# A change to a kernel

A Trainium2 kernel in Tile. Each change is traced through the code before it is run; then its result is given, and at the end why.

## The inputs

From the reference program:

~~~python
D_MODEL = 2048
BATCH = 1
SEQ = 512
DEPTH = 1
DEC_BATCH = 8
DEC_SEQ = 1
PAST_LEN = 4096
PAGE_SIZE = 128
N_META = 16
HEAD_DIM = 64
ATTN_WIDTH = D_MODEL // 2
N_HEADS = ATTN_WIDTH // HEAD_DIM
N_KV_HEADS = N_HEADS // 4
GQA_GROUP = N_HEADS // N_KV_HEADS
WINDOW = 128
BLOCK = 128
ROT_DIM = HEAD_DIM // 4
ROPE_THETA = 500000.0
POOL_WIDTH = D_MODEL - ATTN_WIDTH
POOL_WINDOWS = (2, 4, 8, 16)
N_POOL_GROUPS = len(POOL_WINDOWS)
POOL_GROUP_WIDTH = POOL_WIDTH // N_POOL_GROUPS
POOL_HIST = max(POOL_WINDOWS) - 1
Q_COLS = N_HEADS * HEAD_DIM
KV_COLS = N_KV_HEADS * HEAD_DIM
IN_COLS = Q_COLS + 2 * KV_COLS + POOL_WIDTH
D_FF = ((-(-8 * D_MODEL // 3)) + 255) // 256 * 256
DEEPNORM_ALPHA = (2.0 * DEPTH) ** 0.25
DEEPNORM_BETA = (8.0 * DEPTH) ** -0.25
LN_EPS = 1e-5
NEG_INF = -1e30
kernel_name = "hymba_swa_sink_multiscale_pool_deepnorm_step"
_drawn_inputs = setup_inputs
def setup_inputs(seed: int = 0) -> dict:
    key = jax.random.key(seed)
    ks = jax.random.split(key, 24)
    f32 = jnp.float32
    nrm = lambda k, shape, s: jax.random.normal(k, shape, f32) * s
    w_keep = min(WINDOW, PAST_LEN)
    return {
        "x_prompt": nrm(ks[0], (BATCH, SEQ, D_MODEL), 1.0),
        "x_sample": nrm(ks[1], (DEC_BATCH, DEC_SEQ, D_MODEL), 1.0),
        "cache_k": nrm(ks[2], (DEPTH, DEC_BATCH, w_keep, N_KV_HEADS, HEAD_DIM), 1.0),
        "cache_v": nrm(ks[3], (DEPTH, DEC_BATCH, w_keep, N_KV_HEADS, HEAD_DIM), 1.0),
        "state_pool": nrm(ks[4], (DEPTH, DEC_BATCH, POOL_HIST, POOL_WIDTH), 1.0),
        "meta_tokens": nrm(ks[5], (N_META, D_MODEL), 1.0),
        "ln_in_g": 1.0 + nrm(ks[6], (D_MODEL,), 0.02),
        "ln_in_b": nrm(ks[7], (D_MODEL,), 0.02),
        "w_in": nrm(ks[8], (DEPTH, D_MODEL, IN_COLS), D_MODEL ** -0.5),
        "b_in": nrm(ks[9], (DEPTH, IN_COLS), 0.02),
        "attn_sinks": nrm(ks[10], (DEPTH, N_HEADS), 1.0),
        "w_pool": nrm(ks[11], (DEPTH, N_POOL_GROUPS, POOL_GROUP_WIDTH, POOL_GROUP_WIDTH), POOL_GROUP_WIDTH ** -0.5),
        "pool_scale": 1.0 + nrm(ks[12], (DEPTH, POOL_WIDTH), 0.1),
        "w_o": nrm(ks[13], (DEPTH, D_MODEL, D_MODEL), D_MODEL ** -0.5 * DEEPNORM_BETA),
        "ln1_g": 1.0 + nrm(ks[14], (DEPTH, D_MODEL), 0.02),
        "ln1_b": nrm(ks[15], (DEPTH, D_MODEL), 0.02),
        "w_gate": nrm(ks[16], (DEPTH, D_MODEL, D_FF), D_MODEL ** -0.5),
        "w_up": nrm(ks[17], (DEPTH, D_MODEL, D_FF), D_MODEL ** -0.5),
        "w_down": nrm(ks[18], (DEPTH, D_FF, D_MODEL), D_FF ** -0.5 * DEEPNORM_BETA),
        "ln2_g": 1.0 + nrm(ks[19], (DEPTH, D_MODEL), 0.02),
        "ln2_b": nrm(ks[20], (DEPTH, D_MODEL), 0.02),
    }
def setup_inputs(seed=0):
    import zlib
    import numpy as np
    out = dict(_drawn_inputs(seed))
    spreads = {}
    factors = {'ln_in_g': 2.668,
     'ln_in_b': 2.691,
     'b_in': 7.407,
     'attn_sinks': 8.0,
     'ln1_g': 2.672,
     'ln2_g': 8.497,
     'ln2_b': 8.366,
     'ln1_b': 6.041}
    for name, (base, spread) in spreads.items():
        noise = np.random.default_rng([zlib.crc32(name.encode()), seed]).standard_normal(out[name].shape)
        drawn = base * np.exp(spread * noise) if base else spread * noise
        out[name] = __import__('jax').numpy.asarray(drawn.astype(out[name].dtype))
    for name, factor in factors.items():
        out[name] = (out[name] * factor).astype(out[name].dtype)
    return out
~~~

## The kernel

This version passes the check below. Parts that the changes do not touch are left out, as marked.

~~~python
from contextlib import ExitStack, contextmanager, nullcontext
from itertools import chain
import concourse.bass as bass
import concourse.tile as tile
from concourse import mybir
from concourse._compat import with_exitstack
F32 = mybir.dt.float32
F32R = mybir.dt.float32r
AF = mybir.ActivationFunctionType
ALU = mybir.AluOpType
AX = mybir.AxisListType
P = 128
D = 2048
KT = D // P
SEQ = 512
META = 16
NS = 8
C_ALL = META + NS + SEQ
# ... lines 19 to 21 left out
HN = NTOK // 2
XN = META + HN
XH = [slice(0, XN), slice(XN, C_ALL)]
HEAD_A = [0, 1, 2, 3, 8, 9, 10, 11]
WIN = 128
POOLH = 15
F_TILES = 44
NPAIR = F_TILES // 2
CH = 11
NCH = F_TILES // CH
ALPHA = 2.0 ** 0.25
EPS = 1e-5
NEG = -1e30
WPRIO = 400
NFILL = 8
NF = 5
NKEEP = 2
# ... lines 39 to 45 stand in the diff
NG = 56
NZ = 16
FRW, RRW, MDW = 18960, 24368, 9880
WIDTH = {"pts": 512, "wh": 512, "wl": 512}
PG, PB, PBIAS, PSC, PG1, PB1, PSINK, PSS, NPAR = 0, 16, 32, 52, 60, 76, 92, 108, 110
CC, CS, CM1, CM0, CIND, NCST = 0, 536, 1072, 1328, 1480, 1482
NB0 = C_P + P
SWAP = [i + 8 if i < 8 else i - 8 if i < 16 else i for i in range(32)]
HALF = [slice(0, HN), slice(HN, NTOK)]
KP = 5
WINO = [range(5), range(6, 11), range(11, 16), range(17, 22)]
PLAIN = {5: ((0, 10), (1, 0)), 16: ((2, 10), (3, 0))}
DHALF = [slice(0, NS + 256), slice(NS + 256, NTOK)]
@with_exitstack
def hybrid_step(ctx, tc, xin, w_in, w_o, w_g, w_u, w_d, w_pool, par_d, cst_d, ident_d, ln2gb, kct_d, vc_d, hist_d,
                ck_d, cv_d, sp_d, yp, ys, nkp, nvp, npp, nks, nvs, nps):
# ... lines 62 to 91 left out
        def tile(self, shape, dt, tag=None, name="", bufs=1, at=None):
            n = 1
            for d in shape[1:]:
                n *= d
            tag = tag or name
            if tag not in self.rings:
                self.ring(tag, max(n, WIDTH.get(tag, 0)), dt, bufs)
            slots, w, i = ring = self.rings[tag]
            assert n <= w and bufs == len(slots), (tag, name, n, w, bufs)
            ring[2] += 1
            reg, a = slots[i % bufs if at is None else at]
            t = reg.t[:shape[0], a:a + n]
            if len(shape) > 2:
                names = "abcd"[:len(shape) - 1]
                t = t.rearrange(f"p ({' '.join(names)}) -> p {' '.join(names)}", **dict(zip(names, shape[1:])))
            return t
# ... lines 108 to 118 left out
    bufs = {"raw": NRAW, "row": 16}
    par = cp.tile([P, NPAR], F32, name="par")
    onesd = cp.tile([P, P], F32, name="onesd")
    nc.gpsimd.memset(onesd, 1.0 / D)
    ident = cp.tile([P, P], F32, name="ident")
    h_d = dp.tile([KT, P, NTOK], F32, name="h_d")
    h1_d = dp.tile([KT, P, NTOK], F32, name="h1_d")
# ... lines 126 to 131 left out
    def step(*engines):
        block = nc.cur_bb.bb
        last = block.instructions[-1]
        yield
        code = block.instructions
        start = next(k for k in reversed(range(len(code))) if code[k] is last) + 1
        new = {}
        for i in code[start:]:
            if i.engine in [e.engine for e in engines]:
                new.setdefault(i.engine, []).append(i)
                for j in behind.get(i.engine, ()):
                    tc.add_manual_dep(i, j, mybir.DependencyInfo(mybir.DependencyClass.NoSync,
                                                                 mybir.DependencyReason.DATA), reason="step")
        behind.update({e: [i.name for i in v][-12:] for e, v in new.items()})
# ... lines 146 to 150 left out
    def split(s, name, lo=None):
        wh, wl = [sp[0].tile(list(s.shape), F32R, tag=t, bufs=sp[1]) for t in ("wh", "wl")]
        with tc.high_priority(prio[0]):
            nc.scalar.copy(wh, s)
# ... lines 155 to 168 left out
    def full_block(src, name, out, hi, lo, low=None, apart=False, side=None, between=None):
        def mm(w, g, js):
            for kk in range(4):
                k = g * 4 + kk
                sl = slice(kk * P, (kk + 1) * P)
                products([out[j] for j in js], w[0][:, sl], w[1][:, sl], [hi(k)[j] for j in js], [lo(k)[j] for j in js],
                         k == 0, k == KT - 1)
                if side is not None:
                    next(side)
# ... lines 178 to 190 left out
    def rstd_of(pool, var, n, name):
        w = var.shape[-1]
        if w < HN:
            ve, r, t = [pool.tile([P, NS], F32, tag=f"rs{i}", name=f"rs{i}_{name}", bufs=3)[:n, :w] for i in range(3)]
        else:
            ve, r, t = [pool.tile([P, HN], F32, tag="r" if i == 1 else "t", bufs=1 if i == 1 else NT) for i in range(3)]
        nc.vector.tensor_scalar(ve, var, EPS, None, op0=ALU.add)
        nc.scalar.activation(t, ve, AF.Sqrt)
        nc.vector.reciprocal(r, t)
        nc.vector.tensor_mul(t, r, r)
        nc.vector.tensor_mul(t, t, ve)
        nc.vector.tensor_scalar(t, t, -0.5, 1.5, op0=ALU.mult, op1=ALU.add)
# ... lines 203 to 206 left out
                pool.tile([P, 2], F32, tag="ln_mv", name=f"mv_{name}", bufs=3))
    def stats_end(pool, st, mv, n, name):
        nc.vector.bn_aggr(mv[:n], st[:n].rearrange("p a b -> p (a b)"))
        return mv[:n, 0:1], rstd_of(pool, mv[:n, 1:2], n, name)
    mixf = {}
    with ExitStack() as sa:
        act, pa, px = Pool(rr), Pool(mid, fr, rr), Pool(mid)
        ps = sa.enter_context(tc.tile_pool(name="psA", bufs=4, space=PS))
        def mm_tile(name):
            return ps.tile([P, 512], F32, tag="mm", name=name, bufs=2)
        def aux_tile(shape, tag, name, bufs):
            return ps.tile(shape, F32, tag=tag, name=name, bufs=bufs)
        def zt_tile(name, n=C_ALL):
# ... lines 220 to 229 stand in the diff
                eng.dma_start(xt[i][c], xin[r0:r0 + n, c * 512:(c + 1) * 512])
        kvr, kvw = {}, {}
        def load_kvw(g, eng=nc.sync):
            for i2 in range(2):
# ... lines 234 to 252 stand in the diff
                st[i] = pa.tile([P, 4, 6], F32, tag="ln_st", name=f"st{i}", bufs=3)
# ... lines 254 to 275 stand in the diff
            with step(nc.scalar):
                nc.scalar.activation(t, var, AF.Sqrt, bias=eps)
            with step(nc.vector):
                nc.vector.tensor_scalar(ve, var, EPS, -0.5, op0=ALU.add, op1=ALU.mult)
            return ve, r, t, nmr
        def normalisers(h, ve, r, t, nmr):
            with step(nc.vector):
                nc.vector.reciprocal(r, t)
                nc.vector.tensor_mul(t, r, ve)
                nc.vector.tensor_mul(t, t, r)
                nc.vector.scalar_tensor_tensor(r, t, 1.5, r, op0=ALU.add, op1=ALU.mult)
                nc.vector.scalar_tensor_tensor(nmr, mv[h][:, :r.shape[-1], 0], -1.0, r, op0=ALU.mult, op1=ALU.mult)
            def f(s, i, eng):
                n = s.shape[0]
                if eng is nc.scalar:
                    nc.scalar.activation(s, s, AF.Identity, scale=r[:n, i:i + 1], bias=nmr[:n, i:i + 1])
                else:
                    eng.tensor_scalar(s, s, mv[h][:n, i, 0:1], r[:n, i:i + 1], op0=ALU.subtract, op1=ALU.mult)
            return f
        xw = [x.stop - x.start for x in XH]
        xhi = [act.tile([P, KT, xw[h]], F32R, name=f"xhi{h}") for h in range(2)]
        xlo = [act.tile([P, KT, xw[h]], F32R, name=f"xlo{h}") for h in range(2)]
        last, tps, norm = [], {}, {}
        def x_turn(h, c):
            n = xw[h]
# ... lines 301 to 326 stand in the diff
        fills = {(0, 2): ([(2, 0)], [(2, 1)]), (0, 3): ([(2, 2)], [(2, 3)]),
                 (0, 4): ([(3, 0)], [(3, 1)]), (0, 5): ([(3, 2)], [(3, 3)])}
        def fill(h, k2, i):
            for x in fills.get((h, k2), ((), ()))[i]:
                with step(dve):
                    stats(*x)
# ... lines 333 to 339 stand in the diff
            fill(h, k2, 1)
            x_keep(h, k2, y)
        def norm_rows(n):
# ... lines 343 to 359 stand in the diff
            fill(h, k2, 1)
            x_keep(h, k2, y)
        def in_block(i, name, c0=0, apart=False, side=None):
            halves, cs = (0, 1), (slice(c0, xw[0]), slice(0, xw[1]))
            out = [mm_tile(f"mm_{name}_{h}")[:, cs[h]] for h in halves]
            full_block(w_in[i], name, out, lambda k: [xhi[h][:, k, cs[h]] for h in halves],
                       lambda k: [xlo[h][:, k, cs[h]] for h in halves], apart=apart, side=side)
            return out
        def rope(z, dst, name, c0=0):
            zs = zt_tile(f"zs_{name}")[:, c0:]
            z = z[:, c0:]
            nc.vector.stream_shuffle(zs, z, SWAP)
            nc.vector.tensor_mul(zs, zs, rs[:, c0:])
            nc.vector.tensor_mul(z, z, rc[:, c0:])
            nc.vector.tensor_add(dst[:, c0:], z, zs)
        kT = pa.tile([P, 2, C_ALL], F32, name="kT")
        vtm = pa.tile([P, 5, 256], F32, name="vtm")
        vsT = pa.tile([P, 2, NS], F32, name="vsT")
        zkv = [pa.tile([P, C_ALL], F32, tag=("u", "q")[i // 2], name=f"zkv{i}", bufs=2 + i // 2) for i in range(4)]
        def weight_cast(g, i):
# ... lines 380 to 382 left out
            with step(act_):
                nc.scalar.copy(w[0], x)
            return w, x
        def weight_rest(w, x):
            with step(dve):
                nc.vector.tensor_sub(w[1], x, w[0].bitcast(F32))
        def kv_weights(g, blocks):
            for i in blocks:
                weight_rest(*weight_cast(g, i))
        def kv_mm(h, k2):
            for k in (2 * k2, 2 * k2 + 1):
                sl = slice(k % 4 * P, (k % 4 + 1) * P)
                for i in range(4):
                    wh, wl = kvw[k // 4][i]
                    products([out[i]], wh[:, sl], wl[:, sl], [xhi[h][:, k, :]], [xlo[h][:, k, :]], k == 0, k == KT - 1)
        def kv_banks(h):
# ... lines 399 to 407 stand in the diff
                else:
                    aggregate(i)
        x = root(0)
        w = [weight_cast(0, 0)]
        norm[0] = normalisers(0, *x)
        load_kvw(1)
# ... lines 414 to 428 stand in the diff
            x_rest(0, ks, y[:, ks])
            if k == 0:
# ... lines 431 to 436 stand in the diff
                x_odd(h, 2 * g + 1, n)
                with step(pe):
                    kv_mm(h, 2 * g)
                if n < 8:
                    with step(pe):
                        x_turn(n // 4, n % 4)
                    if n < 7:
                        load_kvw((n + 1) % 4)
                    kvw.pop(n % 4, None)
                    kv_weights(n % 4, range(3))
                    if n == 3:
                        for i in (2, 3):
                            with step(dve):
# ... lines 450 to 452 left out
                    if n == 3:
                        norm[1] = normalisers(1, *x)
# ... lines 455 to 458 left out
            with step(*three):
                for i in range(4):
                    if i % 2:
                        nc.vector.tensor_scalar(zkv[i][:, XH[h]], out[i], par[:, PBIAS + i:PBIAS + i + 1], None,
                                                op0=ALU.add)
                    else:
                        nc.scalar.activation(zkv[i][:, XH[h]], out[i], AF.Identity, bias=par[:, PBIAS + i:PBIAS + i + 1])
                if h == 0:
                    out = kv_banks(1)
        cst = pa.tile([P, NCST], F32, name="cst")
        rc, rs = cst[:, CC:CC + C_ALL], cst[:, CS:CS + C_ALL]
        with tc.issue_after(last[-1]):
            nc.sync.dma_start(cst, cst_d)
        px.close()
        sp[0].close()
        sp[:] = [Pool(rr), WA]
        ko = pa.tile([P, 256], F32, tag="pts", name="ko", bufs=4)
        kvs = pa.tile([P, 2, 256], F32, tag="pts", name="kvs", bufs=4)[:NS]
        prio[0] = WPRIO
        for i in range(2):
            fs = slice(i * P, (i + 1) * P)
            rope(zkv[i], kT[:, i, :], f"k{i}")
            tp = aux_tile([P, 512], "pt", f"tpk{i}", 1)
            nc.tensor.transpose(tp[:, 0:P], kT[:, i, C_ALL - P:C_ALL], ident)
            nc.tensor.transpose(tp[:NS, P:2 * P], kT[:, i, C_S:C_P], ident)
            nc.scalar.copy(ko[:, fs], tp[:, 0:P])
            nc.scalar.copy(kvs[:, 0, fs], tp[:NS, P:2 * P])
        for i in range(2):
            z = zkv[2 + i]
            fs = slice(i * P, (i + 1) * P)
            nc.vector.tensor_copy(vsT[:, i, :], z[:, C_S:C_P])
            tp = aux_tile([P, 512], "pt", f"tpv{i}", 1)
            for c in range(4):
                nc.tensor.transpose(tp[:, c * P:(c + 1) * P], z[:, C_P + c * P:C_P + (c + 1) * P], ident)
            nc.scalar.copy(vtm[:, 0:4, fs], tp.rearrange("p (c f) -> p c f", c=4))
            tq = aux_tile([P, 512], "o", f"tqv{i}", 1)
            nc.tensor.transpose(tq[:META, 0:P], z[:, 0:META], ident)
            nc.tensor.transpose(tq[:NS, P:2 * P], z[:, C_S:C_P], ident)
            nc.scalar.copy(vtm[:META, 4, fs], tq[:META, 0:P])
            nc.scalar.copy(kvs[:, 1, fs], tq[:NS, P:2 * P])
# ... lines 499 to 506 left out
        qd = pa.tile([P, 2, 8, NS], F32, name="qd")
        nc.gpsimd.memset(qd, 0.0)
        def q_block(t):
            out = in_block(4 + t, f"q{t}", META)
            z = zt_tile(f"zq{t}")
            for h, o in enumerate(out):
                nc.vector.tensor_scalar(z[:, (slice(META, XN), XH[1])[h]], o, par[:, PBIAS + 4 + t:PBIAS + 5 + t], 0.125,
                                        op0=ALU.add, op1=ALU.mult)
            q = pa.tile([P, C_ALL], F32, tag="q", name=f"q{t}", bufs=3)
            rope(z, q, f"q{t}", META)
            for j in range(2):
                h = slice(64 * j, 64 * j + 64)
# ... lines 519 to 521 left out
        def att_scores(t, q):
            kt = t // 4
            sc = [[aux_tile([P, 2, 256], "sc", f"sc{t}_{bh}_{j}", 4) for j in range(2)] for bh in range(2)]
            for b in range(4):
                n, k0 = (NB0, 0) if b == 0 else (256, C_P + P * (b - 1))
                for j in range(2):
                    r = slice(64 * j, 64 * j + 64)
# ... lines 529 to 531 left out
        def att_softmax(t, sc):
            soft[t] = []
            sink = [par[:, PSINK + HEAD_A[t] + 4 * j:PSINK + HEAD_A[t] + 4 * j + 1] for j in range(2)]
            for bh in range(2):
                s = pa.tile([P, 2, 2, 256], F32, tag="s", name=f"s{t}_{bh}", bufs=2)
                st = pa.tile([P, 4, 2, 2], F32, tag="sst", name=f"sst{t}_{bh}", bufs=2)
                mx, nm, den, es = st[:, 0], st[:, 1], st[:, 2], st[:, 3]
                for bb in range(2):
                    n = NB0 if bh == 0 and bb == 0 else 256
                    mask = cst[:, CM0:CM0 + NB0] if n == NB0 else cst[:, CM1:CM1 + 256]
                    for j in range(2):
                        nc.vector.tensor_tensor_reduce(out=s[:, bb, j, :n], in0=sc[bh][j][:, bb, :n], in1=mask,
                                                       scale=1.0, scalar=NEG, op0=ALU.add, op1=ALU.max,
                                                       accum_out=mx[:, j, bb:bb + 1])
                for j in range(2):
                    nc.vector.tensor_scalar(nm[:, j], mx[:, j], sink[j], -1.0, op0=ALU.max, op1=ALU.mult)
                for bb in range(2):
                    n = NB0 if bh == 0 and bb == 0 else 256
                    for j in range(2):
                        nc.scalar.activation(s[:, bb, j, :n], s[:, bb, j, :n], AF.Exp, bias=nm[:, j, bb:bb + 1],
                                             accum_out=den[:, j, bb:bb + 1])
                for j in range(2):
                    nc.scalar.activation(es[:, j], nm[:, j], AF.Exp, bias=sink[j])
                nc.vector.tensor_add(den, den, es)
                nc.vector.reciprocal(den, den)
                for bb in range(2):
                    n = NB0 if bh == 0 and bb == 0 else 256
                    for j in range(2):
                        nc.vector.tensor_scalar(s[:, bb, j, :n], s[:, bb, j, :n], den[:, j, bb:bb + 1], None,
                                                op0=ALU.mult)
                soft[t].append(s)
        def att_turn(t):
            pts[t] = []
            for b in range(4):
                s, bb = soft[t][b // 2], b % 2
                tp = aux_tile([P, 2, 2, P], "sc", f"tp{t}_{b}", 4)
                pt = pa.tile([P, 2, 2, P], F32, tag="pts", name=f"pts{t}_{b}", bufs=4)
                if b == 0:
                    for j in range(2):
                        nc.tensor.transpose(tp[:META, 0, j, :], s[:, 0, j, 0:META], ident)
                        nc.tensor.transpose(tp[:, 1, j, :], s[:, 0, j, C_P:C_P + P], ident)
                    nc.scalar.copy(pt[:META, 0], tp[:META, 0])
                    nc.scalar.copy(pt[:, 1], tp[:, 1])
                else:
                    for j in range(2):
                        for c in range(2):
                            nc.tensor.transpose(tp[:, c, j, :], s[:, bb, j, c * P:(c + 1) * P], ident)
                    nc.scalar.copy(pt, tp)
# ... lines 580 to 590 left out
        def u_block(ub, apart=False, side=None):
            w = 2 << (ub // 2)
            hist = pa.tile([P, NS, POOLH], F32, tag="hist", name=f"hist{ub}", bufs=2)
# ... lines 594 to 596 left out
            u = pa.tile([P, C_ALL], F32, tag="u", name=f"u{ub}", bufs=2)
            bias = par[:, PBIAS + 12 + ub:PBIAS + 13 + ub]
            cur = [u] + [zt_tile(f"ws{ub}_{i}") for i in range(ub // 2 + 1)]
            if apart:
                d = pa.tile([P, NTOK], F32, name=f"d{ub}")
            else:
                d = zt_tile(f"d{ub}")
            dh = pa.tile([P, NTOK], F32R, tag="dh", name=f"dh{ub}", bufs=3)
            dl = pa.tile([P, NTOK], F32R, tag="dl", name=f"dl{ub}", bufs=3)
            dd[ub] = dh, dl
            for h, (c0, c1) in enumerate(((C_P, XN), (XN, C_ALL)) if apart else ((C_P, C_ALL),)):
                if h == 0:
                    nc.vector.tensor_scalar(u[:, NS:C_P], out[0][:, 0:META], bias, None, op0=ALU.add)
                    nc.vector.tensor_scalar(u[:, 0:NS], out[0][:, C_S:C_P], bias, None, op0=ALU.add)
                    nc.vector.tensor_scalar(u[:, C_P:XN], out[0][:, C_P:XN], bias, None, op0=ALU.add)
                if c1 == C_ALL:
                    nc.vector.tensor_scalar(u[:, XN:C_ALL], out[1], bias, None, op0=ALU.add)
# ... lines 614 to 617 left out
                nc.vector.scalar_tensor_tensor(d[:, c0 - META:c1 - META], cur[-1][:, c0:c1], 1.0 / w, u[:, c0:c1],
                                               op0=ALU.mult, op1=ALU.subtract)
                if h == 0:
                    hs = pa.tile([P, NS], F32, tag="hs", name=f"hs{ub}", bufs=2)
                    nc.vector.tensor_reduce(out=hs, in_=hist[:, :, POOLH + 1 - w:POOLH], op=ALU.add, axis=AX.X)
                    nc.vector.tensor_add(hs, hs, u[:, 0:NS])
                    nc.vector.scalar_tensor_tensor(d[:, 0:NS], hs, 1.0 / w, u[:, 0:NS], op0=ALU.mult, op1=ALU.subtract)
                ds = slice(c0 - META if h else 0, c1 - META)
                nc.scalar.copy(dh[:, ds], d[:, ds])
                nc.vector.tensor_sub(dl[:, ds], d[:, ds], dh[:, ds].bitcast(F32))
                if c1 < C_ALL:
                    yield
            yield
            tp = aux_tile([P, 512], "pt", f"tpu{ub}", 1)
            nc.tensor.transpose(tp[:POOLH, 0:P], u[:, C_ALL - POOLH:C_ALL], ident)
            nc.tensor.transpose(tp[:NS, P:2 * P], u[:, 0:NS], ident)
            uo = pa.tile([P, 2, P], F32, tag="uo", name=f"uo{ub}", bufs=1)
            nc.scalar.copy(uo[:POOLH, 0], tp[:POOLH, 0:P])
            nc.scalar.copy(uo[:NS, 1], tp[:NS, P:2 * P])
            us = slice(ub * P, (ub + 1) * P)
# ... lines 638 to 641 left out
        def pool_group(g, apart=False):
# ... lines 643 to 647 left out
            for hs in ((0,), (1,)) if apart else ((0, 1),):
                for m, kb in enumerate(kbs):
                    out = [mm_tile(f"pm{g}_{m}_{h}")[:, :HN] for h in hs]
# ... lines 651 to 654 left out
                    for h, o in zip(hs, out):
                        nc.scalar.activation(mixf[kb][:, HALF[h]], o, AF.Copy, scale=par[:, PSC + kb - 8:PSC + kb - 7])
                yield
        def sample_attention():
# ... lines 659 to 662 left out
            for b in range(NS):
                kc = kcs[b // 4][:, b % 4]
                for t4 in range(2):
                    ts = slice(4 * t4, 4 * t4 + 4)
                    nc.tensor.matmul(st_[:, :, ts, b], kc[:, t4, :], qd[:, :, ts, b], start=True, stop=True)
                    yield
            sT = pa.tile([P, 2, 64], F32, tag="smT", name="sT")
            nc.scalar.copy(sT.rearrange("p j n -> p (j n)"), st_.rearrange("p j t b -> p (j t b)"))
            prod = pa.tile([P, 8, NS], F32, tag="smp", name="prod")
            nc.vector.tensor_add(prod, qd[:, 0], qd[:, 1])
            for i in range(2):
                ts = slice(4 * i, 4 * i + 4)
                nc.vector.tensor_mul(prod[:, ts, :], prod[:, ts, :], kT[:, i:i + 1, C_S:C_P].to_broadcast([P, 4, NS]))
            yield
            sp = aux_tile([P, 512], "pt", "smp", 1)
            for j in range(2):
                nc.tensor.transpose(sp[:64, j * P:(j + 1) * P], sT[:, j, :], ident)
            nc.tensor.matmul(sp[:64, 256:258], prod.rearrange("p t b -> p (t b)"), cst[:, CIND:CIND + 2],
                             start=True, stop=True)
            sm = pa.tile([64, 2, 130], F32, tag="sm", name="sm")
            nc.vector.tensor_copy(sm[:, :, 0:P], sp[:64, 0:256].rearrange("p (j k) -> p j k", j=2))
            nc.vector.tensor_copy(sm[:, :, P], sp[:64, 256:258])
            nc.vector.tensor_copy(sm[:, :, P + 1], par[:64, PSS:PSS + 2])
            m = pa.tile([64, 2], F32, tag="smm", name="smm")
            nc.vector.reduce_max(out=m, in_=sm, axis=AX.X)
            nc.vector.tensor_scalar(m, m, -1.0, None, op0=ALU.mult)
            den = pa.tile([64, 2], F32, tag="smd", name="smd")
            for j in range(2):
                nc.scalar.activation(sm[:, j, :], sm[:, j, :], AF.Exp, bias=m[:, j:j + 1], accum_out=den[:, j:j + 1])
            nc.vector.reciprocal(den, den)
            for j in range(2):
                nc.vector.tensor_scalar(sm[:, j, :], sm[:, j, :], den[:, j:j + 1], None, op0=ALU.mult)
            ss = pa.tile([64, 2, 64], F32, tag="sms", name="sms")
            nc.vector.tensor_copy(ss, sm[:, :, P:P + 1].to_broadcast([64, 2, 64]))
            yield
            pp = aux_tile([P, 512], "pt", "smpt", 1)
            for j in range(2):
                nc.tensor.transpose(pp[:, j * 64:(j + 1) * 64], sm[:, j, 0:P], ident[:64, :64])
            nc.tensor.transpose(pp[:, P:P + 64], ss.rearrange("p j k -> p (j k)"), ident[:64, :64])
            pT = pa.tile([P, 3, 8, NS], F32, tag="spT", name="spT")
            nc.scalar.copy(pT.rearrange("p j t b -> p (j t b)"), pp[:, 0:192])
# ... lines 704 to 714 left out
            sv = pa.tile([P, 8, NS], F32, tag="sv", name="sv")
            for i in range(2):
                ts = slice(4 * i, 4 * i + 4)
                nc.vector.tensor_mul(sv[:, ts, :], pT[:, 2, ts, :], vsT[:, i:i + 1, :].to_broadcast([P, 4, NS]))
# ... lines 719 to 725 left out
        def block(n):
            with step(pe):
                if n[0] == "q":
                    qs[int(n[1])] = q_block(int(n[1]))
                else:
                    us.append(u_block(int(n[1]), n == "u7", sample if n == "u6" else None))
                    next(us[-1])
# ... lines 733 to 736 left out
        for t in range(8):
            with step(pe):
# ... lines 739 to 741 left out
                if t >= 6:
                    next(sample)
# ... lines 744 to 747 left out
            if t == 6:
                next(sample)
            with step(pe):
                if t < 7:
                    att_turn(t)
                for u in done:
                    next(u)
                if t == 6:
                    next(sample)
            if t in (3, 5, 6):
                with step(pe):
                    next(pool_group((t - 2) // 2))
            for name in names[1:]:
                block(name)
        with step(pe):
            att_turn(7)
            next(sample)
        g3 = pool_group(3, True)
        for p in range(2):
            with step(pe):
                next(g3)
                next(us[0])
                if p == 0:
                    att_values(7)
                    next(sample)
    for p in (sp[0], act, pa):
# ... lines 774 to 785 left out
    for h in range(2):
        for k2 in range(KT // 2):
            mh[h].append(slot(f"mh{h}_{k2}"))
            ml[h].append(slot(f"ml{h}_{k2}"))
            for kk in range(2):
                s = mixf[2 * k2 + kk][:, HALF[h]]
                nc.scalar.copy(mh[h][k2][:, kk, :], s)
                nc.vector.tensor_sub(ml[h][k2][:, kk, :], s, mh[h][k2][:, kk, :].bitcast(F32))
# ... lines 794 to 800 left out
    both = lambda x: x.rearrange("p (a b) -> p a b", a=1).to_broadcast([P, 2, HN])
    pivot, ss1, sq1 = [], [], []
    def shifted(a, name, at):
# ... lines 804 to 807 left out
        nc.scalar.activation(sq, a, AF.Square)
# ... lines 809 to 821 left out
    def out_proj(h, side=None):
        zs = pb.tile([P, HN], F32, tag="zs", bufs=2)
        for m in range(KT):
# ... lines 825 to 833 left out
            if h and m == 9:
                pp = bank("pivot")
                nc.tensor.matmul(pp, onesd, zs, start=True, stop=True)
                pivot.append(fill_tile("pivot", 0)[:, 0, :])
                nc.scalar.activation(pivot[0], pp, AF.Copy, scale=D / (9.0 * P))
                ss1.append(fill_tile("ss1", 1))
            z = z1[h][k2][:, j, :]
            nc.vector.scalar_tensor_tensor(z, hb[:, j, :], ALPHA, out, op0=ALU.mult, op1=ALU.add)
# ... lines 842 to 852 left out
            if side is not None:
                next(side, None)
        return zs
    bop = {n: [(slot(f"{n}h{i}"), slot(f"{n}l{i}")) for i in range(4)] for n in ("b11", "b21")}
    def put(name, i, s):
        hi, lo = bop[name][i]
        nc.scalar.copy(hi, s)
        nc.vector.tensor_sub(lo, s, hi.bitcast(F32))
    def ln1(h, zs):
        mp = bank(f"mean{h}")
        nc.tensor.matmul(mp, onesd, zs, start=True, stop=True)
        mean = pb.tile([P, HN], F32, tag="zs", bufs=2)
        vp = bank(f"var{h}")
        if h == 0:
            nc.scalar.copy(mean, mp)
            yield
            for k2 in range(8):
                a = z1[h][k2]
                nc.vector.tensor_sub(a, a, both(mean))
                if k2 == 0:
                    ss = fill_tile("ss", 0)
                    nc.scalar.activation(ss, a, AF.Square)
                else:
                    sq = t_tile(f"sq{h}_{k2}")
                    nc.scalar.activation(sq, a, AF.Square)
# ... lines 878 to 880 left out
            for j in range(2):
                nc.tensor.matmul(vp, onesd, ss[:, j, :], start=(j == 0), stop=(j == 1))
        else:
            for j in range(2):
                nc.tensor.matmul(vp, onesd, ss1[0][:, j, :], start=(j == 0), stop=False)
            nc.tensor.matmul(vp, onesd, sq1[0], start=False, stop=True)
# ... lines 887 to 889 left out
        else:
# ... lines 891 to 895 left out
            ve, t = less[:, 0, :], less[:, 1, :]
            r = pb.tile([P, HN], F32, tag="r", bufs=1)
            with tc.high_priority(LP):
                with step(dve):
                    dve.tensor_sub(mean, mp, pivot[0])
                nc.scalar.activation(ve, mean, AF.Square)
# ... lines 902 to 918 left out
        def norm(k2):
            a = z1[h][k2]
            nc.vector.tensor_mul(a, a, both(r))
            for j in range(2):
                k = 2 * k2 + j
                nc.scalar.activation(a[:, j, :], a[:, j, :], AF.Identity, scale=par[:, PG1 + k:PG1 + k + 1],
                                     bias=par[:, PB1 + k:PB1 + k + 1])
# ... lines 926 to 1106 left out
        a.next = b
# ... lines 1108 to 1125 left out
    rows, raws = ap_.rings["row"], wp.rings["raw"]
# ... lines 1127 to 1132 left out
    rows[0] = sorted((x for x in order if x[1] not in end), key=lambda x: x[1])
    rows[2] = -(6 * NPAIR + 2 * (NPAIR - len(PLAIN))) % 14
    bufs.update(raw=NRAW + 1, row=14)
# ... lines 1136 to 1226 left out
    def column_pair(c, j):
# ... lines 1228 to 1230 left out
        ac = acc4[j]
# ... lines 1232 to 1244 left out
        def add(t, a, b, op):
# ... lines 1246 to 1335 left out
    g, before = [column_pair(0, j) for j in range(2)]
# ... lines 1337 to 1371 left out
        before = g
# ... lines 1373 to 1394 left out
    pe, dve, act_ = nc.tensor, nc.vector, nc.scalar
# ... lines 1396 to 1398 left out
    class Rows:
# ... lines 1400 to 1409 left out
        def turn(self, q, hs, onto):
            tp = bank(f"tz{self.k}_{q}{hs.start}", hs.stop - hs.start)
# ... lines 1412 to 1415 left out
        def out(self, q, tp, hs=slice(0, 512), n=0):
# ... lines 1417 to 1427 left out
        def part(self, q):
            with step(pe):
                tp = self.turn(q, slice(0, 512), False)
            self.out(q, tp)
        def onto(self, q, between=None):
            for n, hs in enumerate([slice(0, 256), slice(256, 512)] if (self.k, q) == (3, 3) else [slice(0, 512)]):
                for f in range(4):
                    with step(pe):
                        if f == 0:
                            tp = self.turn(q, hs, True)
# ... lines 1438 to 1460 left out
        def newton(self):
            t, ve, r = self.t, self.ve, self.r
# ... lines 1463 to 1469 left out
        def scale(self, q, parts=1):
# ... lines 1471 to 1547 left out
    rows = [Rows(k) for k in range(4)]
# ... lines 1549 to 1621 left out
        nc.scalar.activation(diag, ident, AF.Copy, scale=x.r)
# ... lines 1623 to 1635 left out
def _layout(i):
# ... lines 1637 to 1647 left out
    rows = np.concatenate([qcols, np.arange(1024, 2048)])
# ... lines 1649 to 1651 left out
    par = np.concatenate([cols(i["ln_in_g"]), cols(i["ln_in_b"]), cols(b_in[order]), cols(i["pool_scale"][0]),
# ... lines 1653 to 1712 left out
~~~

## The check

Each version is built for the chip and then run in the instruction-level simulator with its race detector on. The run must end, and the outputs must be finite and agree with the reference within bounds. A version can fail by a data race, a semaphore race, a deadlock, NaN or inf, wrong values, a read of memory that it has not written, or a refusal by the build. The simulator fills memory that was never written with NaN and refuses most reads of bytes that still belong to an earlier tile. Tile gives a tile its slot at its first write; tiles of one tag take their slots in the order in which the code first writes them, while other ready work may be reordered; a deadlock over slots is found when the kernel is built.

## Change 1, to the kernel above

~~~diff
--- before.py
+++ after.py
@@ -39,7 +39,7 @@
 LP = 600
 WK = 7
 WA = 4
-NWARM = 52
+WARMS = (24, 6, 8, 14)
 WB = 5
 NRAW = 5
 NT = 3
@@ -220,10 +220,16 @@
             return pa.tile([P, 2 * XN], F32, tag="zt", name=name, bufs=4)[:, :n]
         spans = [(0, P), (P, P), (XN, P), (XN + P, P)]
         xt = [[row_tile(f"x{i}_{c}", 512) for c in range(4)] for i in range(4)]
-        xe = px.tile([P, D], F32, name="xe")
+        xe = px.tile([P, 512], F32, name="xe")
+        ye = px.tile([P, KT, 32], F32, name="ye")
+        grp = px.tile([P, 5, 32], F32, name="grp").rearrange("p a t -> p (a t)")
+        small_e = [px.tile([P, NS], F32, name=f"{n}_e")[:, 0:w] for n, w in
+                   (("ac", 2), ("nm", 2), ("ve", 1), ("r", 1), ("u", 1))]
+        px.tile([P, 824], F32, name="rest")
+        nc.gpsimd.memset(small_e[0], 0.0)
         eps = pa.tile([P, 1], F32, name="eps")
         nc.gpsimd.memset(eps, EPS)
-        mv = [pa.tile([P, 3, 2], F32, name=f"mv{h}") for h in range(2)]
+        mv = [pa.tile([P, 2, 2], F32, name=f"mv{h}") for h in range(2)]
         def load_x(i, eng=nc.sync):
             r0, n = spans[i]
             for c in range(4):
@@ -234,19 +240,19 @@
                 kvr[g, i2] = raw = wp.tile([P, 1024], F32, tag="raw", bufs=NRAW)
                 eng.dma_start(raw.rearrange("p (b c) -> p b c", b=2),
                               w_in[2 * i2:2 * i2 + 2, :, g * 512:(g + 1) * 512].rearrange("b p c -> p b c"))
-        nc.sync.dma_start(xe[0:32], xin[256:288, :])
-        nc.sync.dma_start(xe[32:64], xin[C_ALL - 32:C_ALL, :])
-        nc.gpsimd.memset(xe[64:P], 0.0)
+        for ps_, rows in ((slice(0, 80), xin[256:276, :]), (slice(80, P), xin[C_ALL - 12:C_ALL, :])):
+            nc.sync.dma_start(xe[ps_], rows.rearrange("t (c f) -> (t c) f", c=4))
+        nc.scalar.dma_start(ident, ident_d)
         load_x(1, nc.scalar)
         load_x(0)
         nc.scalar.activation(mv[1][:, 0, 0:1], onesd[:, 0:1], AF.Sqrt)
-        nc.sync.dma_start(ident, ident_d)
         nc.sync.dma_start(par, par_d)
         load_kvw(0)
         wb = aux_tile([P, 512], "o", "wb", 1)
-        for j in range(NWARM):
-            nc.tensor.matmul(wb[:, 0:P], onesd, onesd, start=True, stop=True)
-        nc.gpsimd.memset(mv[0], 0.0)
+        def warm(n):
+            with step(nc.tensor):
+                for j in range(n):
+                    nc.tensor.matmul(wb[:, 0:P], onesd, onesd, start=True, stop=True)
         st = {}
         def stats(i, c):
             if c == 0:
@@ -254,22 +260,67 @@
             nc.vector.bn_stats(st[i][:, c, :], xt[i][c])
         def aggregate(i):
             nc.vector.bn_aggr(mv[i // 2][:, i % 2, :], st[i].rearrange("p a b -> p (a b)"))
-        def stats_e():
-            t = pa.tile([P, 2, 2, 256], F32, tag="s", name="sq_e", bufs=2).rearrange("p a b c -> p (a b c)")[:64]
-            ac = pa.tile([P, 2, 2], F32, name="ac")[:64]
-            nm = pa.tile([P, 1], F32, name="nm_e")[:64]
-            for i in range(2):
-                for c in range(2):
-                    x = xe[:64, c * 1024:(c + 1) * 1024]
-                    if i == 0:
-                        nc.scalar.activation(t, x, AF.Identity, accum_out=ac[:, i, c:c + 1])
-                    else:
-                        nc.scalar.activation(t, x, AF.Square, bias=nm, accum_out=ac[:, i, c:c + 1])
-                nc.scalar.activation(t[:, 0:2], ac[:, i], AF.Identity, scale=1.0 / D, accum_out=mv[0][:64, 2, i:i + 1])
-                if i == 0:
-                    nc.scalar.activation(nm, mv[0][:64, 2, 0:1], AF.Copy, scale=-1.0)
+        def extra_rows():
+            dve, act_ = nc.vector, nc.scalar
+            t = pa.tile([P, 2, 2, 256], F32, tag="s", name="sq_e", bufs=2).rearrange("p a b c -> p (a b c)")[:, :512]
+            gm, gs = grp[:, 0:P], grp[:, P:P + 32]
+            g = gm.rearrange("p (t a) -> p a t", a=4)
+            ac, nm, ve, r, u = small_e
+            mp = mm_tile("mean_e")
+            with step(dve):
+                i4 = ident.rearrange("p (t a) -> p a t", a=4)
+                nc.vector.tensor_add(gs, i4[:, 0], i4[:, 1])
+                nc.vector.tensor_add(g[:, 0], i4[:, 2], i4[:, 3])
+                nc.vector.tensor_add(gs, gs, g[:, 0])
+                nc.vector.tensor_scalar(g, gs.rearrange("p (a t) -> p a t", a=1).to_broadcast([P, 4, 32]), 1.0 / D, None,
+                                        op0=ALU.mult)
+            with step(act_):
+                nc.scalar.activation(t, xe, AF.Identity, accum_out=ac[:, 0:1])
+            warm(WARMS[0])
+            with step(nc.tensor):
+                nc.tensor.matmul(mp[:, 0:2], gm, ac, start=True, stop=True)
+            yield
+            with step(act_):
+                nc.scalar.activation(nm[:, 0:1], mp[:, 0:1], AF.Copy, scale=-1.0)
+                nc.scalar.activation(t, xe, AF.Square, bias=nm[:, 0:1], accum_out=ac[:, 1:2])
+            warm(WARMS[1])
+            with step(nc.tensor):
+                nc.tensor.matmul(mp[:, 2:4], gm, ac, start=True, stop=True)
+            yield
+            with step(act_):
+                nc.scalar.activation(u, mp[:, 3:4], AF.Sqrt, bias=eps)
+            with step(dve):
+                nc.vector.tensor_scalar(ve, mp[:, 3:4], EPS, -0.5, op0=ALU.add, op1=ALU.mult)
+                nc.vector.reciprocal(r, u)
+                nc.vector.tensor_mul(u, r, ve)
+                nc.vector.tensor_mul(u, u, r)
+                nc.vector.scalar_tensor_tensor(r, u, 1.5, r, op0=ALU.add, op1=ALU.mult)
+                nc.vector.tensor_mul(nm[:, 1:2], nm[:, 0:1], r)
+            with step(act_):
+                nc.scalar.activation(xe, xe, AF.Identity, scale=r, bias=nm[:, 1:2])
+            yield
+            te = mm_tile("xte").rearrange("p (k n) -> p k n", k=4)
+            warm(WARMS[2])
+            with step(nc.tensor):
+                for kk in range(4):
+                    nc.tensor.transpose(te[:, kk], xe[:, kk * P:(kk + 1) * P], ident)
+            with step(act_):
+                for c in range(4):
+                    nc.scalar.copy(ye[:, 4 * c:4 * c + 4, :], te.rearrange("p k (t c) -> p c k t", c=4)[:, c])
+            warm(WARMS[3])
+            for o, op in ((PG, ALU.mult), (PB, ALU.add)):
+                nc.gpsimd.tensor_tensor(ye, ye, par[:, o:o + KT].rearrange("p (k o) -> p k o", o=1)
+                                        .to_broadcast([P, KT, 32]), op=op)
+            yield
+            for h in range(2):
+                ys, xs = (slice(0, 20), slice(28, 32))[h], slice(256, xw[h])
+                with step(act_):
+                    nc.scalar.copy(xhi[h][:, :, xs], ye[:, :, ys])
+                with step(dve):
+                    nc.vector.tensor_sub(xlo[h][:, :, xs], ye[:, :, ys], xhi[h][:, :, xs].bitcast(F32))
+                yield
         def root(h):
-            w = 3 - h
+            w = 2
             var = mv[h][:, :w, 1]
             ve, r, t = [pa.tile([P, NS], F32, tag=f"rs{i}", name=f"rs{i}_x{h}", bufs=3)[:, :w] for i in range(3)]
             nmr = pa.tile([P, 3], F32, name=f"nmr{h}")[:, :w]
@@ -301,26 +352,26 @@
             for kk in range(4):
                 tps[h, 4 * c + kk] = tp = aux_tile([P, 512], ["sc", "sc", "pt", "o"][kk], f"xt{h}_{c}{kk}",
                                                    4 if kk < 2 else 1)
-                for i in (0, 1, 2) if h == 0 else (2, 0, 1):
-                    x, o = (xe[:, c * 512:(c + 1) * 512], 256 - 60 * h) if i == 2 else (xt[2 * h + i][c], i * P)
-                    nc.tensor.transpose(tp[:, o:o + P], x[:, kk * P:(kk + 1) * P], ident)
+                for i in range(2):
+                    nc.tensor.transpose(tp[:, i * P:(i + 1) * P], xt[2 * h + i][c][:, kk * P:(kk + 1) * P], ident)
         act_, dve, pe = nc.scalar, nc.vector, nc.tensor
         def x_out(h, k, y, eng):
             g, b = [par[:, o + k:o + k + 1] for o in (PG, PB)]
             with step(eng):
                 if eng is act_:
-                    nc.scalar.activation(y, tps[h, k][:, :xw[h]], AF.Identity, scale=g, bias=b)
+                    nc.scalar.activation(y, tps[h, k][:, :256], AF.Identity, scale=g, bias=b)
                 else:
-                    nc.vector.tensor_scalar(y, tps[h, k][:, :xw[h]], g, b, op0=ALU.mult, op1=ALU.add)
+                    nc.vector.tensor_scalar(y, tps[h, k][:, :256], g, b, op0=ALU.mult, op1=ALU.add)
         def y_tile(h, k2):
             return zt_tile(f"y{h}_{k2}", 2 * xw[h]).rearrange("p (a b) -> p a b", a=2)
         def x_cast(h, ks, y):
             with step(act_):
-                nc.scalar.copy(xhi[h][:, ks, :], y)
+                nc.scalar.copy(xhi[h][:, ks, :256], y[:, :, :256])
         def x_rest(h, ks, y):
             with step(dve):
-                nc.vector.tensor_sub(xlo[h][:, ks, :], y, xhi[h][:, ks, :].bitcast(F32))
+                nc.vector.tensor_sub(xlo[h][:, ks, :256], y[:, :, :256], xhi[h][:, ks, :256].bitcast(F32))
         def x_keep(h, k2, y):
+            nc.gpsimd.tensor_copy(y[:, :, 256:], ye[:, 2 * k2:2 * k2 + 2, (slice(0, 20), slice(28, 32))[h]])
             if h == 0:
                 y = y[:, :, META:]
             last.append(nc.sync.dma_start(h_d[2 * k2:2 * k2 + 2, :, HALF[h]].rearrange("k p c -> p k c"), y).ins)
@@ -333,7 +384,7 @@
         def x_even(h, k2):
             y, ks = y_tile(h, k2), slice(2 * k2, 2 * k2 + 2)
             for j in (1, 0):
-                x_out(h, 2 * k2 + j, y[:, j, :], act_)
+                x_out(h, 2 * k2 + j, y[:, j, :256], act_)
             x_cast(h, ks, y)
             fill(h, k2, 0)
             x_rest(h, ks, y)
@@ -343,17 +394,12 @@
             for i in range(2):
                 with step(act_):
                     norm[n // 4](xt[2 * (n // 4) + i][n % 4], i, act_)
-        def norm_extra(n):
-            if n < 4:
-                with step(dve):
-                    norm[0](xe[:64, n * 512:(n + 1) * 512], 2, dve)
         def x_odd(h, k2, n):
             y, ks = y_tile(h, k2), slice(2 * k2, 2 * k2 + 2)
-            x_out(h, 2 * k2 + 1, y[:, 1, :], act_)
-            x_out(h, 2 * k2, y[:, 0, :], dve)
+            x_out(h, 2 * k2 + 1, y[:, 1, :256], act_)
+            x_out(h, 2 * k2, y[:, 0, :256], dve)
             if n < 8:
                 norm_rows(n)
-                norm_extra(n)
             x_cast(h, ks, y)
             fill(h, k2, 0)
             x_rest(h, ks, y)
@@ -399,9 +445,11 @@
             return [mm_tile(f"kv{i}_{h}")[:, :xw[h]] for i in range(2)] + \
                    [aux_tile([P, 512], "sc", f"kv{i}_{h}", 4)[:, :xw[h]] for i in (2, 3)]
         three = (pe, dve, act_)
-        with step(dve, act_):
-            stats_e()
+        extra = extra_rows()
+        next(extra)
         for i, c in ((1, 0), (1, 1), (1, 2), (0, 0), (1, 3), (0, 1), (1, 4), (0, 2), (0, 3), (0, 4)):
+            if (i, c) in ((1, 1), (1, 2), (0, 0)):
+                next(extra)
             with step(dve):
                 if c < 4:
                     stats(i, c)
@@ -414,15 +462,15 @@
         load_x(2)
         load_x(3)
         norm_rows(0)
-        norm_extra(0)
+        next(extra)
         weight_rest(*w[0])
         w.append(weight_cast(0, 1))
         with step(pe):
             x_turn(0, 0)
         out = kv_banks(0)
         y = y_tile(0, 0)
-        x_out(0, 0, y[:, 0, :], dve)
-        x_out(0, 1, y[:, 1, :], act_)
+        x_out(0, 0, y[:, 0, :256], dve)
+        x_out(0, 1, y[:, 1, :256], act_)
         for k in range(2):
             ks = slice(k, k + 1)
             x_cast(0, ks, y[:, ks])
@@ -431,6 +479,7 @@
                 weight_rest(*w[1])
         x_keep(0, 0, y)
         kv_weights(0, (2, 3))
+        next(extra)
         for h in range(2):
             for g in range(4):
                 n = h * 4 + g + 1
~~~

### Trace

1. Hunks, in order.
 - `NWARM` becomes `WARMS = (24, 6, 8, 14)`.
 - In pool `px` the 2048-word `xe` becomes `xe` (512), `ye`, `grp`, five small tiles and `rest`. `mv` shrinks to `[P, 2, 2]`.
 - The extra rows load as (row, quarter) partitions, `ident` moves to the scalar queue, the memsets of `xe[64:P]` and `mv[0]` go, and `warm(n)` replaces the fixed loop on `wb` (tag "o").
 - `stats_e` is replaced by the generator `extra_rows`, which takes two "mm" banks. `root` uses w = 2.
 - `x_turn`, `x_out`, `x_cast`, `x_rest`, `x_even` and `x_odd` narrow to 256 columns. `x_keep` gains a GpSimd copy. `norm_extra` goes.
 - The driver gains six `next(extra)` calls.

2. Space in `px`. The words are 512 + 16·32 = 512 + 5·32 = 160 + 5·8 = 40 + 824, which is 2048, exactly the old `xe`. Names are distinct, so `assert n <= w and bufs == len(slots)` holds for each ring. `rest` is never written or read. `pa` loses `ac`, `nm_e` and four words of `mv`, so it only shrinks; the allocator's own lines are left out.

3. Row mapping. `xin[256:276, :]` gives 20·4 = 80 partitions and `xin[C_ALL - 12:C_ALL, :]` gives 12·4 = 48, together 128. Partition 4t+c holds quarter c of extra row t. t = 0..19 are rows 256..275; t = 20..31 are rows 524..535, so `slice(28, 32)` is rows 532..535. `spans` covers 0..255 and 276..531 with XN = 276. What is missing is exactly 256..275 and 532..535, so the slices `(slice(0, 20), slice(28, 32))[h]` are right. All 128 partitions are written by DMA, so dropping the memset of `xe[64:P]` leaves nothing unwritten.

4. The grouping matrix. `gs[p,t]` sums `ident[p, 4t+a]` over a = 0..3: columns 0 and 1 go to `gs`, 2 and 3 to `g[:, 0]`, then they are added. It is 1 where p//4 = t. `g` spreads it to `gm[p, 4t+a]` times 1/D. In `lhsT.T @ rhs`, output partition m gets the sum over its four partitions divided by 2048, which is the mean when `ac[:,0]` is a 512-long sum. The source `gs` (words 128..159) is disjoint from `gm` (0..127), so the broadcast does not overlap its output.

5. Is `ac[:, 1]` read before any write? The first matmul takes both columns. `nc.gpsimd.memset(small_e[0], 0.0)` fills both and is traced earlier. The second matmul sees `ac[:,1:2]` from the Square with bias minus the mean, so `mp[:, 3:4]` is the variance.

6. PSUM bits in `mp`. Both matmuls have `start=True` on one bank, so the second clears the bits that the first set. The Trainium skill's PSUM page says that `first_mm` clears bits, not data, and no later matmul adds onto these columns. `mp[:, 0:1]` is also consumed before that: matmul 2 needs `ac[:,1]`, which needs `nm`, which read `mp[:, 0:1]`. The four transposes into `te` each write their own 128 columns, with nothing accumulating.

7. Could ACT and DVE collide on `mp[:, 3:4]`? `activation(u, mp[:, 3:4], ...)` and `tensor_scalar(ve, mp[:, 3:4], ...)` read one bank from two engines, which that page lists as a collision even for reads. Both go through one tile, and Tile serializes any same-bank pair of two engines within a tensor. Moreover `reciprocal(r, u)` follows, with dependencies tracked.

8. Normalisation. ve = -0.5(var+eps), r = 1/u, u = r·ve·r, r = (u+1.5)·r: one Newton step, correct. `nm[:, 1:2]` = -mean·r, and Identity with scale `r` gives (x-mean)·r. `u` is written by ACT, then by DVE. Legal operands: `[P, 1]` pointers for ACT, and `eps` is memset before.

9. Transposes and `ye`. `te[f, kk, 4t+c]` is feature c·512+kk·128+f of row t. The copy for c writes `ye[:, 4c+kk, t]`, which is feature tile k = 4c+kk. That matches `PG + k`. The GpSimd mult and add read `par` broadcast as [P, 16, 32] and `ye`, all SBUF, so the ban on PSUM for GpSimd is respected. Their stale-read hazard concerns partitions of another core; each core here rereads its own, and Tile tracks the dependency besides.

10. Trips of the generator. Yields: mean, variance, normalise, `ye`, h = 0, h = 1, six. Calls: one before the loop, three at (1,1), (1,2), (0,0), one after `norm_rows(0)`, one after `kv_weights(0, (2, 3))`, six. None exceeds the yields. h = 0 is traced before the first `x_keep(0, 0, y)` and any printed `kv_mm`; h = 1 before the loop. No call sits inside a `with step`.

11. Coverage of `xhi`. `kv_mm` reads `xhi[h][:, k, :]` over 276 or 260 columns. `x_cast` writes :256 and the generator 256:276 or 256:260, for all 16 k. `xlo` is likewise covered. `x_turn` fills 0..255 of each `tps` bank, and `x_out` reads only `[:, :256]`. For `y`, x_out gives :256 and `nc.gpsimd.tensor_copy(y[:, :, 256:], ...)` gives 20 or 4 columns, before the DMA to `h_d`. In the first trip, `y[:, ks]` is [P,1,276], sliced again legally.

12. Slots and deadlock. Tag "mm" has two slots: `mean_e`, `xte`, then `kv0_0`, `kv1_0`. `mean_e`'s last readers are `u` and `ve`, `xte`'s are the four copies into `ye`; all are traced before `kv_banks(0)` and wait on nothing from it. Tag "o" has one slot: every `warm` is issued by the fourth `next`, before `x_turn(0, 0)` writes the next "o" tile. The NoSync edges from `step` run from later to earlier code only, and each value is produced earlier in trace order, so no cycle forms.

13. Removed code. The `mv[0]` memset served the partial third column. Now `bn_aggr` writes both `i % 2` entries on all partitions for i = 0 and 1 before `root(0)`, and `var`, `r`, `nmr` are two wide. `normalisers` slices `mv[h][:, :2, 0]`. Other users of `NWARM` or `norm_extra` could sit in omitted lines; none is printed.

14. Closing `px`. The last `x_keep(1, ...)` reads `ye` within the kv loop, traced before `px.close()`; any reuse of `mid` afterwards is an ordinary tracked write after read.

15. Weighing. No fault followed through. The riskiest new access is `kv_mm`'s full-width read of `xhi`, closed by `nc.scalar.copy(xhi[h][:, :, xs], ye[:, :, ys])` traced beforehand. Next is the exact refill of the `mid` layout, which adds to 2048. The forecast is that the version passes, with residual doubt about omitted allocator lines.

Verdict before the run: it passes the check (chance of passing: 83 in 100).

### Result

The version passed the check.

## Why change 1 passed

A near version read memory that it had not written, or went out of bounds:

~~~text
RuntimeError: Attempt to read data for sbuf tensor mid_a_62 (id: 8) accessed memory that's partially uninitialized
~~~

From that version to this one:

~~~diff
--- before.py
+++ after.py
@@ -227,4 +227,5 @@
                    (("ac", 2), ("nm", 2), ("ve", 1), ("r", 1), ("u", 1))]
         px.tile([P, 824], F32, name="rest")
+        nc.gpsimd.memset(small_e[0], 0.0)
         eps = pa.tile([P, 1], F32, name="eps")
         nc.gpsimd.memset(eps, EPS)
~~~

The weak place is the first statistics matmul, `nc.tensor.matmul(mp[:, 0:2], gm, ac, start=True, stop=True)`. Its moving operand is both columns of `ac`. Apart from the memset, only `accum_out=ac[:, 0:1]` has written to `ac` before it; `ac[:, 1:2]` is filled later by the Square, which needs this matmul's mean.

`nc.gpsimd.memset(small_e[0], 0.0)` writes both columns first, and `ac` is `small_e[0]`. The deciding rule, given by the check and the message, is that a plain matmul's read of never-written bytes in an operand is refused, whether or not the value is used later.

The near version lacks only that memset and stops with "sbuf tensor mid_a_62 ... partially uninitialized". The message names no instruction. By the printed code the reader is this matmul: the added line writes only `ac`, a tile of `px`, which draws on `mid`; the only printed readers of `ac` are the two statistics matmuls, and without the memset the second column is still unwritten at the first of them.

The product of that column goes to `mp[:, 1]`. The printed lines read only `mp[:, 0:1]` and `mp[:, 3:4]`, and matmul columns do not mix, so by the code a stale value there would not reach an output (not run on a chip).

The other risk is coverage: `x_cast` and `x_rest` write columns up to 256 of `xhi` and `xlo`, and `nc.scalar.copy(xhi[h][:, :, xs], ye[:, :, ys])` and the `xlo` subtraction write the rest before the printed `kv_mm` calls.

The trace in hindsight. Step 5 decided it: it asked whether `ac[:, 1]` is read before any write and closed that with the memset, the very line whose absence stopped the near version. Step 15 nevertheless ranked the full-width `xhi` read as riskiest. The recounts hold: 512 + 512 + 160 + 40 + 824 = 2048 words; 80 + 48 = 128 partitions; six yields and six `next(extra)` calls. Steps 2, 13 and 15 left doubts about omitted allocator lines and omitted users of `NWARM` or `norm_extra`; the pass settles these for the checked build.

To carry over. When a matmul takes a whole small tile whose columns are filled at different times, check that every column has a write before the first matmul, even a column whose product is not used.
